# A change to a kernel

A Trainium2 kernel in raw Bass. Each change is traced through the code before it is run; then its result is given, and at the end why.

## The inputs

From the reference program:

~~~python
D_MODEL = 1024
BATCH = 1
SEQ = 256
DEPTH = 2
N_A_LAYERS = DEPTH // 2
N_B_LAYERS = DEPTH - N_A_LAYERS
S5_GROUP = 16
S5_GROUPS = D_MODEL // S5_GROUP
S5_STATE = 64
N_HEADS = 16
HEAD_DIM = D_MODEL // N_HEADS
MOBA_BLOCK = 256
MOBA_TOPK = 3
Q_CHUNK = 32
D_FF = 256 * ((8 * D_MODEL // 3 + 255) // 256)
EPS = 1e-6
NEG = -1e30
kernel_name = 'hybrid_s5_moba_macaron_yoco'
_drawn_inputs = setup_inputs
def setup_inputs(seed: int = 0) -> dict:
    key = jax.random.key(seed)
    ks = jax.random.split(key, 22)
    f32 = jnp.float32
    n_a, n_b = N_A_LAYERS, N_B_LAYERS
    G, P, GC = S5_GROUPS, S5_STATE, S5_GROUP
    def nrm(k, shape, scale):
        return jax.random.normal(k, shape, f32) * scale
    def gain(k, shape):
        return 1.0 + 0.02 * jax.random.normal(k, shape, f32)
    n_idx = jnp.arange(P, dtype=f32)
    return {
        'x': jax.random.normal(ks[0], (BATCH, SEQ, D_MODEL), f32),
        'ffn1_norm': gain(ks[1], (DEPTH, D_MODEL)),
        'ffn1_w_in': nrm(ks[2], (DEPTH, D_MODEL, 2 * D_FF), D_MODEL ** -0.5),
        'ffn1_w_out': nrm(ks[3], (DEPTH, D_FF, D_MODEL), D_FF ** -0.5),
        'mix_norm': gain(ks[4], (DEPTH, D_MODEL)),
        'ffn2_norm': gain(ks[5], (DEPTH, D_MODEL)),
        'ffn2_w_in': nrm(ks[6], (DEPTH, D_MODEL, 2 * D_FF), D_MODEL ** -0.5),
        'ffn2_w_out': nrm(ks[7], (DEPTH, D_FF, D_MODEL), D_FF ** -0.5),
        's5_a_re': -0.5 + 0.01 * jax.random.normal(ks[8], (n_a, G, P), f32),
        's5_a_im': math.pi * n_idx + 0.01 * jax.random.normal(ks[9], (n_a, G, P), f32),
        's5_b_re': nrm(ks[10], (n_a, G, P, GC), (2 * GC) ** -0.5),
        's5_b_im': nrm(ks[11], (n_a, G, P, GC), (2 * GC) ** -0.5),
        's5_c_re': nrm(ks[12], (n_a, G, GC, P), P ** -0.5),
        's5_c_im': nrm(ks[13], (n_a, G, GC, P), P ** -0.5),
        's5_d': nrm(ks[14], (n_a, D_MODEL), 1.0),
        's5_log_step': jax.random.uniform(ks[15], (n_a, G), f32, math.log(1e-3), math.log(1e-1)),
        's5_w_glu': nrm(ks[16], (n_a, D_MODEL, 2 * D_MODEL), D_MODEL ** -0.5),
        'kv_norm': gain(ks[17], (D_MODEL,)),
        'w_kv': nrm(ks[18], (D_MODEL, 2 * D_MODEL), D_MODEL ** -0.5),
        'w_q': nrm(ks[19], (n_b, D_MODEL, D_MODEL), D_MODEL ** -0.5),
        'w_o': nrm(ks[20], (n_b, D_MODEL, D_MODEL), D_MODEL ** -0.5),
        'final_norm': gain(ks[21], (D_MODEL,)),
    }
def setup_inputs(seed=0):
    import zlib
    import numpy as np
    out = dict(_drawn_inputs(seed))
    spreads = {}
    factors = {'ffn1_norm': 4.609,
     'mix_norm': 5.778,
     'ffn2_norm': 5.108,
     's5_a_re': 8.0,
     's5_b_re': 2.77,
     's5_b_im': 2.745,
     's5_c_re': 2.786,
     's5_c_im': 2.774,
     'kv_norm': 7.363,
     'final_norm': 2.751}
    for name, (base, spread) in spreads.items():
        noise = np.random.default_rng([zlib.crc32(name.encode()), seed]).standard_normal(out[name].shape)
        drawn = base * np.exp(spread * noise) if base else spread * noise
        out[name] = __import__('jax').numpy.asarray(drawn.astype(out[name].dtype))
    for name, factor in factors.items():
        out[name] = (out[name] * factor).astype(out[name].dtype)
    return out
~~~

## The kernel

This version passes the check below. Parts that the changes do not touch are left out, as marked.

~~~python
import math
from contextlib import ExitStack
import concourse.bass as bass
from concourse import mybir
ALU = mybir.AluOpType
ACT = mybir.ActivationFunctionType
F32 = mybir.dt.float32
F32R = mybir.dt.float32r
AX_X = mybir.AxisListType.X
P = 128
TOK = 256
TT = TOK // P
D = 1024
DT = D // P
FF = 2816
FT = FF // P
HEADS = 16
HD = D // HEADS
PAIRS = HEADS // 2
SW = P + TOK
EPS = 1e-6
S5_G, S5_J, S5_N = 64, 16, 64
GP = S5_G // 2
PPT = GP // DT
STEP = 4
CH = TOK // STEP
NB = 512
HB = NB // 2
KU = 2
UW = KU * NB
RAW = 6
WS = 4
LEAD = 3
SMALLS = 27
BD_STEPS = 11
NEG = -1e30
ROUND = 1.5 * 2.0 ** 23
TWO_PI = (6.28125, 0.0019350051879882812, 2.0 * math.pi - 6.28125 - 0.0019350051879882812)
PI_LOW = 3.1415925
PHASES = [
# ... lines 41 to 45 left out
WEIGHTS = ("in0", "out0", "glu", "in1", "out1", "k", "v", "in2", "out2", "q", "o", "in3", "out3")
X_OF = {2: [(2, 1)], 4: [(3, 0), (4, 1)], 8: [(5, 0)], 10: [(6, 0)]}
FINAL = 12
class Phase:
    def __init__(self, n, name, blocks, kt, xbuf):
        self.n, self.name, self.blocks, self.kt, self.xbuf = n, name, blocks, kt, xbuf
        self.upb = kt // KU
        self.units = blocks * self.upb
def plan():
    out, unit, block, drained, acts, hid, sq, xt, xs, kq = [], 0, 0, 0, 0, 0, 0, 0, 0, 0
# ... lines 56 to 58 left out
        p.drained0, p.kq0 = drained, kq
# ... lines 60 to 69 left out
def trunk(nc, io, out):
    phases = plan()
# ... lines 72 to 74 left out
    def sb(name, shape, dt=F32, where=None):
        return (where or ctx).enter_context(nc.sbuf_tensor(name, shape, dt))
    def sem(name):
        return ctx.enter_context(nc.semaphore(name))
    with ctx:
# ... lines 80 to 85 left out
        prod = sb("prod", [P, 2, TT, HB])
        act_out = sb("act_out", [P, TT, HB])
        ident = sb("ident", [P, P])
        gains = sb("gains", [P, 7, DT])
# ... lines 90 to 111 left out
            pr = sb("pr", [P, 2, 2, SW], F32, area)
            pt = sb("pt", [P, 2, 2, SW], F32, area)
        hid_hi = sb("hid_hi", [P, FT, TOK], F32R)
        hid_lo = sb("hid_lo", [P, FT, TOK], F32R)
# ... lines 116 to 133 left out
        q_sb = sb("q_sb", [P, DT, TOK])
        kq = sb("kq", [P, TT, NB])
        o_tok = sb("o_tok", [P, 2, TT, P])
        mn = sb("mn", [P, HEADS, TT])
        rsum = sb("rsum", [P, 2, 2 * TT])
        last_gain = sb("last_gain", [P, D])
        x_hi, x_lo = (x0_hi, x1_hi), (x0_lo, x1_lo)
        fin = sb("fin", [P, TT, D])
        ps = ctx.enter_context(nc.psum_tensor("ps", [P, 8, 512], F32))
        KT, TA, TB = 4, 6, 7
        HN_BANK = (4, 5, 6, 7)
        def bank(gb, tok):
            return 2 * ((gb + 1) % 2) + tok
        landed = [sem(f"landed{i}") for i in range(RAW)]
        hi_done = sem("hi_done")
        lo_done = sem("lo_done")
        unit_used = sem("unit_used")
        tok0_done = sem("tok0_done")
        drained = sem("drained")
        kq_drained = sem("kq_drained")
        act_ready = sem("act_ready")
        hid_turned = sem("hid_turned")
        hid_hi_done = sem("hid_hi_done")
        hid_ready = sem("hid_ready")
        x_in = [sem(f"x_in{c}") for c in range(DT // 2)]
        h_in = [sem(f"h_in{q}") for q in range(TT)]
# ... lines 160 to 165 left out
        h_turned = sem("h_turned")
        x_hi_done = sem("x_hi_done")
        x_ready = sem("x_ready")
        gain_in = sem("gain_in")
        s5_exp = sem("s5_exp")
# ... lines 171 to 188 left out
        kq_ready = sem("kq_ready")
# ... lines 190 to 206 left out
        bank_read = {}
# ... lines 208 to 222 left out
        turned = {nc_: i for i, nc_ in enumerate((n, c) for n in (2, 4, 8, 10) for c in range(DT // 2))}
        NORM = {0: 1, 5: 4, 6: 4, 7: 4, 3: 3, 9: 5, 11: 6}
# ... lines 225 to 227 left out
        def _(sp):
            def load(gu):
                p, v = units[gu]
                if gu >= RAW:
                    sp.wait_ge(lo_done, gu - RAW + 1)
                b, j = divmod(v, p.upb)
                sp.dma_start(raw[:, gu % RAW, :], io[WEIGHTS[p.n]][b, :, j * UW:j * UW + UW])\
                  .then_inc(landed[gu % RAW], 16)
            for c in range(DT // 2):
                sp.dma_start(xt[:, 2 * c:2 * c + 2, :], io["xt"][:, 2 * c:2 * c + 2, :])\
                  .then_inc(x_in[c], 16)
                load(c)
            for q in range(TT):
                sp.dma_start(h[:, q, :], io["x"][q, :, :]).then_inc(h_in[q], 16)
            for gu in range(DT // 2, len(units)):
                load(gu)
            for n in range(2):
                for q in range(TT):
                    cols = slice(NB * n, NB * n + NB)
                    sp.wait_ge(out_ready, TT * n + q + 1)
                    sp.dma_start(out[q, :, cols], fin[:, q, cols]).then_inc(out_sent, 16)
            sp.wait_ge(out_sent, 16 * 2 * TT)
        @block.gpsimd
        def _(pool):
            pool.memset(ident[:, :], 0.0).then_inc(pool_step, 1)
            pool.memset(mhalf[:, :], -0.5).then_inc(consts, 1)
            pool.wait_ge(pool_step, 1)
# ... lines 255 to 271 left out
            steps = [7]
            def link(ins):
                ins.then_inc(pool_step, 1)
                steps[0] += 1
                pool.wait_ge(pool_step, steps[0])
            def tt(o, a, b, op):
                link(pool.tensor_tensor(o, a, b, op))
            def ts(o, a, s1, s2, op0=ALU.mult, op1=ALU.add):
                link(pool.tensor_scalar(o, a, s1, s2, op0, op1))
            def inverse_rms(n):
                count, parts = sq_at[n]
                pool.wait_ge(sq_done, count)
                tt(ms[:, :], ss[:, :, 0], ss[:, :, 1], ALU.add)
                for c in range(2, parts):
                    tt(ms[:, :], ms[:, :], ss[:, :, c], ALU.add)
                ts(ms[:, :], ms[:, :], 1.0 / D, EPS)
                pool.tensor_tensor(rs[:, :], ms[:, :], mhalf[:, :], ALU.pow).then_inc(rs_ready, 1)
            (A_RE, A_IM, LS, DTM, XA, TH, KK, RR, COS, MAG, SIN, HALF, LR, LI, NR, DEN, FR, FI,
             T1, T2, PR, PI, QR, QI, MAG4, UR, UI) = range(27)
            def s(i):
                return sm[:, i, :]
            def cmul(o_r, o_i, a_r, a_i, b_r, b_i, t1, t2):
                tt(t1, a_r, b_r, ALU.mult)
                tt(t2, a_i, b_i, ALU.mult)
                tt(o_r, t1, t2, ALU.subtract)
                tt(t1, a_r, b_i, ALU.mult)
                tt(t2, a_i, b_r, ALU.mult)
                tt(o_i, t1, t2, ALU.add)
# ... lines 300 to 338 left out
            def wide(i):
                return s(i).unsqueeze(2).broadcast_to([P, GP, S5_J])
            def t(i):
                return tmp[:, i, :].rearrange("p (g j) -> p g j", j=S5_J)
# ... lines 343 to 358 left out
                def b(i):
                    return s(i).unsqueeze(2).broadcast_to([P, GP, w])
                def part(k):
                    a = tmp[:, 2 * k:2 * k + 2, :].rearrange("p a x -> p (a x)")[:, 0:GP * w]
                    return a.rearrange("p (g c) -> p g c", c=w)
# ... lines 364 to 369 left out
            made["s5"] = steps[0]
            pool.wait_ge(unit_used, phases[1].unit0 + phases[1].units)
            for d in range(DT):
                b = d % 2
# ... lines 374 to 406 left out
            inverse_rms(8)
            pool.wait_ge(unit_used, phases[8].unit0 + phases[8].units)
            for q0, c0, w in ((0, 0, P), (P, P, TOK)):
                pool.iota(dist[:, c0:c0 + w], [[1, w]], base=-q0, channel_multiplier=-1,
                          allow_small_or_imprecise_dtypes=True).then_inc(dist_ready, 1)
            pool.wait_ge(dist_ready, 2)
            for q0, c0, w in ((0, 0, P), (P, P, TOK)):
# ... lines 414 to 423 left out
        def _(act):
            act.dma_start(gains[:, :, :], io["gains"]).then_inc(par_in, 16)
            act.dma_start(skip[:, :], io["skip"]).then_inc(par_in, 16)
            act.dma_start(sm[:, 0, :], io["a_re"]).then_inc(s5_a_in, 16)
# ... lines 428 to 437 left out
            def split(gu):
                if gu >= len(units):
                    return
                act.wait_ge(landed[gu % RAW], 16 * (gu // RAW + 1))
                if gu >= WS:
                    act.wait_ge(unit_used, gu - WS + 1)
                act.activation(w_hi[:, gu % WS, :], raw[:, gu % RAW, :], ACT.Copy)\
                   .then_inc(hi_done, 1)
            def block_done(p, b, q):
                if q == 0:
                    act.wait_ge(tok0_done, p.block0 + b + 1)
                else:
                    act.wait_ge(unit_used, p.unit0 + (b + 1) * p.upb)
            def gate(p, b):
                for q in range(TT):
                    block_done(p, b, q)
                    if b == 0 and q == 0 and p.name == "in":
                        act.wait_ge(rs_ready, NORM[p.n])
                    if p.block0 + b > 0:
                        act.wait_ge(drained, p.drained0 + TT * (b - 1) + q + 1)
                    act.wait_ge(sq_done, tally["sq"])
                    if p.name == "in":
                        act.activation(act_out[:, q, :], ps[:, bank(p.block0 + b, q), 0:HB],
                                       ACT.Silu, scale=rs[:, q:q + 1]).then_inc(act_ready, 1)
                    else:
                        act.activation(act_out[:, q, :], ps[:, bank(p.block0 + b, q), HB:NB],
                                       ACT.Sigmoid).then_inc(act_ready, 1)
            def high_hidden(p, b):
                hb = p.hid0 + b
                act.wait_ge(hid_turned, hb + 1)
                act.activation(hid_hi[:, 2 * b:2 * b + 2, :].rearrange("p f x -> p (f x)"),
                               ps[:, KT + hb % 2, :], ACT.Copy).then_inc(hid_hi_done, 1)
            def squares(p, b, w):
                for q in range(TT):
                    act.wait_ge(drained, p.drained0 + TT * b + q + 1)
                    act.wait_ge(sq_done, tally["sq"])
                    tally["sq"] += 1
                    act.activation(act_out[:, q, :] if w == HB else
                                   act_out[:, :, :].rearrange("p q x -> p (q x)"),
                                   h[:, q, w * b:w * b + w], ACT.Square,
                                   accum_out=ss[:, q, b:b + 1]).then_inc(sq_done, 1)
            def high_x(n, c):
                act.wait_ge(h_turned, turned[n, c] + 1)
                for gain, buf in X_OF[n]:
                    for i in range(2):
                        d = 2 * c + i
                        act.activation(x_hi[buf][:, d, :],
                                       ps[:, TA + turned[n, c] % 2, i * TOK:i * TOK + TOK],
                                       ACT.Copy, scale=gains[:, gain, d:d + 1]).then_inc(x_hi_done, 1)
            def drain_kq(p, b):
                if b == 0:
                    act.wait_ge(rs_ready, NORM[p.n])
                for q in range(TT):
                    block_done(p, b, q)
                    if p.kq0 or b:
                        act.wait_ge(kq_turned, p.kq0 + TT * b)
                    act.activation(kq[:, q, :], ps[:, bank(p.block0 + b, q), :], ACT.Copy,
                                   scale=rs[:, q:q + 1]).then_inc(kq_drained, 1)
            def after(p, b, j):
                if p.name in ("in", "glu") and j == 0:
                    gate(p, b)
                if p.name == "in" and j == 2:
                    high_hidden(p, b)
                if p.name == "glu" and j == 1:
                    squares(p, b, HB)
                    high_x(p.n, b)
                if p.name in ("out", "o") and j == 0:
                    squares(p, b, NB)
                if p.n in (4, 8, 10) and j == 1:
                    for c in (2 * b, 2 * b + 1):
                        high_x(p.n, c)
                if p.name in ("k", "q") and j == 0:
                    drain_kq(p, b)
            def dense(n, chained=True):
                p = phases[n]
                for b in range(p.blocks):
                    for j in range(p.upb):
                        if b:
                            after(p, b - 1, j)
                        elif chained:
                            after(phases[n - 1], phases[n - 1].blocks - 1, j)
                        split(p.unit0 + b * p.upb + j + LEAD)
                        if n == 0 and b == 0 and j == 1:
                            s5_angles()
            def s5_angles():
                act.wait_ge(s5_small, 1)
                act.activation(sm[:, 9, :], sm[:, 4, :], ACT.Exp).then_inc(s5_exp, 1)
                act.activation(sm[:, 10, :], sm[:, 7, :], ACT.Sin).then_inc(s5_exp, 1)
                act.activation(sm[:, 11, :], sm[:, 7, :], ACT.Sin, scale=0.5).then_inc(s5_exp, 1)
            act.wait_ge(par_in, 32)
            for d in range(DT):
                if d % 2 == 0:
                    act.wait_ge(x_in[d // 2], 16)
                act.activation(x_hi[0][:, d, :], xt[:, d, :], ACT.Copy, scale=gains[:, 0, d:d + 1])\
                   .then_inc(x_hi_done, 1)
                if d == 1:
                    split(0)
# ... lines 535 to 551 left out
            def input_tile(d):
                act.wait_ge(hn_turned, d // 2 + 1)
                act.activation(u[:, d, :].rearrange("p (s c) -> p s c", c=CH),
                               ps[:, HN_BANK[d // 2], d % 2 * TOK:d % 2 * TOK + TOK]
                               .rearrange("p (c s) -> p s c", s=STEP),
                               ACT.Copy, scale=gains[:, 1, d:d + 1]).then_inc(u_ready, 1)
            def prep_copy(d):
                act.wait_ge(prep_done, d + 1)
                if d >= 2:
                    act.wait_ge(v_done, d - 1)
                for r, b in ((0, TA), (1, TB)):
                    act.activation(w2_t[:, d % 2, r, :, :].rearrange("p s x -> p (s x)"), ps[:, b, :],
                                   ACT.Copy).then_inc(prep_copied, 1)
            def k_copy(d):
                act.wait_ge(k_done, d + 1)
                if d >= 2:
                    act.wait_ge(y_done, d - 1)
                act.activation(k_t[:, d % 2, :, :].rearrange("p s x -> p (s x)"),
                               ps[:, TA, 0:P], ACT.Copy).then_inc(k_copied, 1)
            def gelu(d):
                act.wait_ge(y_done, d + 1)
                if d >= 2:
                    act.wait_ge(x_ready, DT + d - 1)
                act.activation(prod[:, 0, d % 2, :].rearrange("p (c s) -> p c s", s=STEP),
                               ps[:, 4 + d % 2, 0:TOK].rearrange("p (s c) -> p c s", c=CH),
                               ACT.Gelu_apprx_tanh).then_inc(z_ready, 1)
                act.wait_ge(z_ready, d + 1)
                act.activation(x_hi[0][:, d, :], prod[:, 0, d % 2, :], ACT.Copy).then_inc(x_hi_done, 1)
            prep_copy(0)
            for d in range(DT):
# ... lines 582 to 592 left out
            gelu(DT - 1)
            dense(2, False)
            dense(3)
            act.dma_start(last_gain[:, :], io["last_gain"].broadcast_to([P, D])).then_inc(gain_in, 16)
            for n in range(4, 10):
                dense(n)
            def exps(i):
                if i >= 2:
                    act.wait_ge(t_done, i - 1)
                for g in range(2):
                    for q, a, w in ((0, 0, P), (1, P, TOK)):
                        act.wait_ge(mn_ready, 4 * i + 2 * g + q + 1)
                        act.activation(pr[:, i % 2, g, a:a + w], sc[:, i % 2, g, a:a + w], ACT.Exp,
                                       scale=-1.0, bias=mn[:, 2 * i + g, q:q + 1]).then_inc(exp_done, 1)
            def pt_copy(i):
                act.wait_ge(t_done, i + 1)
                if i >= 2:
                    act.wait_ge(o_done, i - 1)
                for g in range(2):
                    act.activation(pt[:, i % 2, g, :], ps[:, 2 + g, 0:SW], ACT.Copy)\
                       .then_inc(pt_ready, 1)
            def high_o(i):
                act.wait_ge(o_turned, i + 1)
                act.activation(x_hi[1][:, i, :], ps[:, 5, 0:TOK], ACT.Copy).then_inc(x_hi_done, 1)
            exps(0)
            drain_kq(phases[9], 1)
            exps(1)
            for i in range(PAIRS + 2):
                if i < PAIRS:
                    pt_copy(i)
                if i + 2 < PAIRS:
                    exps(i + 2)
                if i >= 2:
                    high_o(i - 2)
            dense(10, False)
            dense(11)
            dense(12)
            squares(phases[12], 1, NB)
        @block.vector
        def _(dve):
            tally = {"x": 0, "step": 0}
            def link(ins):
                ins.then_inc(dve_step, 1)
                tally["step"] += 1
                dve.wait_ge(dve_step, tally["step"])
            def split(gu):
                if gu >= len(units):
                    return
                dve.wait_ge(hi_done, gu + 1)
                dve.tensor_tensor(w_lo[:, gu % WS, :], raw[:, gu % RAW, :],
                                  w_hi[:, gu % WS, :].bitcast(F32), ALU.subtract)\
                   .then_inc(lo_done, 1)
            def block_done(p, b, q):
                if q == 0:
                    dve.wait_ge(tok0_done, p.block0 + b + 1)
                else:
                    dve.wait_ge(unit_used, p.unit0 + (b + 1) * p.upb)
            def low_x(src, dst, d, gain=None):
                tally["x"] += 1
                dve.wait_ge(x_hi_done, tally["x"])
                if gain is None:
                    ins = dve.tensor_tensor(dst[1][:, d, :], src, dst[0][:, d, :].bitcast(F32),
                                            ALU.subtract)
                else:
                    ins = dve.scalar_tensor_tensor(dst[1][:, d, :], src, gains[:, gain, d:d + 1],
                                                   dst[0][:, d, :].bitcast(F32),
                                                   ALU.mult, ALU.subtract)
                ins.then_inc(x_ready, 1)
            def low_turned(n, c):
                dve.wait_ge(x_hi_done, tally["x"] + 2 * len(X_OF[n]))
                for gain, buf in X_OF[n]:
                    for i in range(2):
                        low_x(ps[:, TA + turned[n, c] % 2, i * TOK:i * TOK + TOK],
                              (x_hi[buf], x_lo[buf]), 2 * c + i, gain)
            def gated(p, b):
                for q in range(TT):
                    dve.wait_ge(act_ready, p.acts0 + TT * b + q + 1)
                    gb = p.block0 + b
                    if p.name == "in":
                        hb = p.hid0 + b
                        if hb >= 2:
                            dve.wait_ge(hid_turned, hb - 1)
                        dve.scalar_tensor_tensor(prod[:, hb % 2, q, :], ps[:, bank(gb, q), HB:NB],
                                                 rs[:, q:q + 1], act_out[:, q, :],
                                                 ALU.mult, ALU.mult).then_inc(drained, 1)
                    else:
                        cols = slice(HB * b, HB * b + HB)
                        link(dve.tensor_tensor(prod[:, 0, q, :], ps[:, bank(gb, q), 0:HB],
                                               act_out[:, q, :], ALU.mult))
                        dve.tensor_tensor(h[:, q, cols], h[:, q, cols], prod[:, 0, q, :], ALU.add)\
                           .then_inc(drained, 1)
            def low_hidden(p, b):
                hb = p.hid0 + b
                dve.wait_ge(hid_hi_done, hb + 1)
                dve.tensor_tensor(hid_lo[:, 2 * b:2 * b + 2, :].rearrange("p f x -> p (f x)"),
                                  ps[:, KT + hb % 2, :],
                                  hid_hi[:, 2 * b:2 * b + 2, :].rearrange("p f x -> p (f x)")
                                  .bitcast(F32), ALU.subtract).then_inc(hid_ready, 1)
            def residual(p, b):
                for q in range(TT):
                    block_done(p, b, q)
                    cols = slice(NB * b, NB * b + NB)
                    dve.scalar_tensor_tensor(h[:, q, cols], ps[:, bank(p.block0 + b, q), :],
                                             0.5 if p.name == "out" else 1.0, h[:, q, cols],
                                             ALU.mult, ALU.add).then_inc(drained, 1)
            def values(p, b):
                if b == 0:
                    dve.wait_ge(rs_ready, NORM[p.n])
                for q in range(TT):
                    block_done(p, b, q)
                    dve.tensor_scalar(v_sb[:, q, HEADS // 2 * b:HEADS // 2 * (b + 1), 0:HD],
                                      ps[:, bank(p.block0 + b, q), :]
                                      .rearrange("p (n x) -> p n x", x=HD),
                                      rs[:, q:q + 1], None, ALU.mult).then_inc(drained, 1)
            def turned_kq(p, b):
                for c in range(2):
                    t = p.kq0 + 2 * b + c
                    d = 4 * b + 2 * c
                    dve.wait_ge(kq_turned, t + 1)
                    dst = (k_sb if p.name == "k" else q_sb)[:, d:d + 2, :]
                    dve.tensor_scalar(dst.rearrange("p f x -> p (f x)"), ps[:, KT + c, :],
                                      1.0 if p.name == "k" else HD ** -0.5, None, ALU.mult)\
                       .then_inc(kq_ready, 1)
            def after(p, b, j):
                if p.name in ("in", "glu") and j == 0:
                    gated(p, b)
                if p.name == "in" and j == 2:
                    low_hidden(p, b)
                if p.name == "glu" and j == 1:
                    low_turned(p.n, b)
                if p.name in ("out", "o") and j == 0:
                    residual(p, b)
                if p.n in (4, 8, 10) and j == 1:
                    for c in (2 * b, 2 * b + 1):
                        low_turned(p.n, c)
                if p.name == "v" and j == 0:
                    values(p, b)
                if p.name in ("k", "q") and j == 1:
                    turned_kq(p, b)
            def score_banks(i):
                return (0, 1) if i % 2 else (6, 7)
            def bias_min(i):
                dve.wait_ge(s_done, i + 1)
# ... lines 736 to 738 left out
                for g in range(2):
                    n = 2 * i + g
                    for q, a, w in ((0, 0, P), (1, P, TOK)):
                        dve.tensor_tensor_reduce(out=sc[:, i % 2, g, a:a + w],
# ... lines 743 to 745 left out
                                                 accum_out=mn[:, n, q:q + 1]).then_inc(mn_ready, 1)
            def dense(n, chained=True):
                p = phases[n]
                for b in range(p.blocks):
                    for j in range(p.upb):
                        if b:
                            after(p, b - 1, j)
                        elif chained:
                            after(phases[n - 1], phases[n - 1].blocks - 1, j)
                        split(p.unit0 + b * p.upb + j + LEAD)
                        if n == 9 and b == 1 and j == 3:
                            bias_min(0)
# ... lines 758 to 771 left out
            for c in range(2):
                for q in range(TT):
                    dve.tensor_scalar(hn[:, q, NB * c:NB * c + NB], h[:, q, NB * c:NB * c + NB],
                                      rs[:, q:q + 1], None, ALU.mult).then_inc(hn_ready, 1)
            def table(t, d):
                return t[:, PPT * d:PPT * d + PPT, :].unsqueeze(2).broadcast_to([P, PPT, 2, CH])
            def wait_steps(n):
                tally["step"] += n
                dve.wait_ge(dve_step, tally["step"])
            def scan_tile(d):
# ... lines 782 to 792 left out
                dve.tensor_tensor(rot_in[:, :, 1, :], rot_a[:, :, 1, :], rot_b[:, :, 0, :],
                                  ALU.subtract).then_inc(dve_step, 1)
                wait_steps(2)
                dve.wait_ge(bd_ready, BD_STEPS * (d + 1))
# ... lines 797 to 808 left out
                dve.tensor_tensor(states[:, b, :, 0, :], rot_a[:, :, 0, :], rot_b[:, :, 1, :],
                                  ALU.subtract).then_inc(st_ready, 1)
                dve.tensor_tensor(states[:, b, :, 1, :], rot_a[:, :, 1, :], rot_b[:, :, 0, :],
                                  ALU.add).then_inc(st_ready, 1)
            def add_skip(d):
                dve.wait_ge(k_copied, d + 1)
                dve.scalar_tensor_tensor(k_t[:, d % 2, 0, :], eye[:, :], skip[:, d:d + 1],
                                         k_t[:, d % 2, 0, :], ALU.mult, ALU.add).then_inc(k_ready, 1)
            for d in range(DT + 2):
# ... lines 818 to 822 left out
                if d >= 2:
                    low_x(prod[:, 0, d % 2, :], (x_hi[0], x_lo[0]), d - 2)
            dense(2, False)
            for n in range(3, 10):
                dense(n)
            def normalise(i):
                dve.wait_ge(o_done, i + 1)
                if i >= 2:
                    dve.wait_ge(o_turned, i - 1)
                o = ps[:, 4, 0:2 * TT * (HD + 1)].rearrange("p (x c) -> p x c", c=HD + 1)
                link(dve.reciprocal(rsum[:, i % 2, :].unsqueeze(2), o[:, :, HD:HD + 1]))
                dve.tensor_tensor(o_tok[:, i % 2, :, :].rearrange("p q (g c) -> p (q g) c", g=2),
                                  o[:, :, 0:HD],
                                  rsum[:, i % 2, :].unsqueeze(2).broadcast_to([P, 2 * TT, HD]),
                                  ALU.mult).then_inc(o_ready, 1)
            bias_min(1)
            turned_kq(phases[9], 1)
            for i in range(PAIRS + 2):
                if i + 2 < PAIRS:
                    bias_min(i + 2)
                if 1 <= i <= PAIRS:
                    normalise(i - 1)
                if i >= 2:
                    low_x(ps[:, 5, 0:TOK], (x_hi[1], x_lo[1]), i - 2)
            dense(10, False)
            dense(11)
            dense(12)
            residual(phases[12], 1)
            dve.wait_ge(gain_in, 16)
            dve.wait_ge(rs_ready, 7)
            for n in range(2):
                for q in range(TT):
                    cols = slice(NB * n, NB * n + NB)
                    dve.scalar_tensor_tensor(fin[:, q, cols], h[:, q, cols], rs[:, q:q + 1],
                                             last_gain[:, cols], ALU.mult, ALU.mult)\
                       .then_inc(out_ready, 1)
        @block.tensor
        def _(pe):
            def mm(o, w, x, start, stop):
                return pe.matmul(o, w, x, start=start, stop=stop, skip_group_check=True)
            def turn_hidden(p, b):
                hb = p.hid0 + b
                pe.wait_ge(drained, p.drained0 + TT * (b + 1))
                if hb >= 2:
                    pe.wait_ge(hid_ready, hb - 1)
                if p.n == 7 and b < 2:
                    pe.wait_ge(kq_ready, 4)
                for f in range(2):
                    for q in range(TT):
                        last = pe.transpose(ps[:, KT + hb % 2, f * TOK + q * P:f * TOK + q * P + P],
                                            prod[:, hb % 2, q, f * P:f * P + P], ident[:, :])
                last.then_inc(hid_turned, 1)
            def turn_h(p, c):
                t = turned[p.n, c]
                if c >= 2 or p.n != 2:
                    before = (p.n, c - 2) if c >= 2 else ({4: 2, 8: 4, 10: 8}[p.n], c + 2)
                    pe.wait_ge(x_ready, bank_read[before])
                for i in range(2):
                    for q in range(TT):
                        d = 2 * c + i
                        last = pe.transpose(ps[:, TA + t % 2, i * TOK + q * P:i * TOK + q * P + P],
                                            h[:, q, d * P:d * P + P], ident[:, :])
                last.then_inc(h_turned, 1)
            def turn_kq(p, b):
                pe.wait_ge(kq_drained, p.kq0 + TT * (b + 1))
                for c in range(2):
                    t = p.kq0 + 2 * b + c
                    if t >= 2:
                        pe.wait_ge(kq_ready, t - 1)
                    for i in range(2):
                        for q in range(TT):
                            a = (2 * c + i) * P
                            last = pe.transpose(ps[:, KT + c, i * TOK + q * P:i * TOK + q * P + P],
                                                kq[:, q, a:a + P], ident[:, :])
                    last.then_inc(kq_turned, 1)
            def after(p, b, j):
                if p.name == "in" and j == 1:
                    turn_hidden(p, b)
                if p.name == "glu" and j == 0:
                    pe.wait_ge(drained, p.drained0 + TT * (b + 1))
                    turn_h(p, b)
                if p.n in (4, 8, 10) and j == 0:
                    pe.wait_ge(drained, p.drained0 + TT * (b + 1))
                    for c in (2 * b, 2 * b + 1):
                        turn_h(p, c)
                if p.name in ("k", "q") and j == 0:
                    turn_kq(p, b)
            def unit(p, b, j):
                gu = p.unit0 + b * p.upb + j
                gb = p.block0 + b
                hi, lo = (hid_hi, hid_lo) if p.name == "out" else (x_hi[p.xbuf], x_lo[p.xbuf])
                pe.wait_ge(lo_done, gu + 1)
                if p.name == "out" and b == 0:
                    pe.wait_ge(hid_ready, phases[p.n - 1].hid0 + j + 1)
                for q in range(TT):
                    if j == 0 and gb >= 2:
                        before, c = blocks[gb - 2]
                        if before.name in ("k", "q"):
                            pe.wait_ge(kq_drained, before.kq0 + TT * c + q + 1)
                        else:
                            pe.wait_ge(drained, before.drained0 + TT * c + q + 1)
                    o = ps[:, bank(gb, q), :]
                    for i in range(KU):
                        k = KU * j + i
                        if b == 0 and q == 0 and p.name not in ("out", "v"):
                            pe.wait_ge(x_ready, x_at[p.n, k])
                        x, xl = hi[:, k, q * P:q * P + P], lo[:, k, q * P:q * P + P]
                        a = slice(i * NB, i * NB + NB)
                        mm(o, x, w_hi[:, gu % WS, a], k == 0, False)
                        mm(o, x, w_lo[:, gu % WS, a], False, False)
                        last = mm(o, xl, w_hi[:, gu % WS, a], False, k == p.kt - 1)
                    if q == 0 and j == p.upb - 1:
                        last.then_inc(tok0_done, 1)
                last.then_inc(unit_used, 1)
            def dense(n, chained=True):
                p = phases[n]
                for b in range(p.blocks):
                    for j in range(p.upb):
                        unit(p, b, j)
                        if b:
                            after(p, b - 1, j)
                        elif chained:
                            after(phases[n - 1], phases[n - 1].blocks - 1, j)
                        if n == 9 and b == 1 and j >= 2:
                            scores(j - 2)
            def scores(i):
                pe.wait_ge(kq_ready, 4 + i // 2 + 1)
                if i == 1:
                    pe.wait_ge(kq_drained, phases[9].kq0 + TT)
                if i >= 2:
                    pe.wait_ge(mn_ready, 4 * (i - 1))
                for q, a, w in ((0, 0, P), (1, P, TOK)):
                    for g in range(2):
                        rows = slice(HD * g, HD * g + HD)
                        last = mm(ps[:, ((0, 1) if i % 2 else (6, 7))[g], a:a + w],
                                  q_sb[rows, i, q * P:q * P + P], k_sb[rows, i, 0:w], True, True)
                last.then_inc(s_done, 1)
            pe.wait_ge(consts, 2)
            dense(0, False)
            dense(1)
            def prepare(d):
# ... lines 964 to 970 left out
                for r, at in ((0, TA), (1, TB)):
                    for t in range(STEP):
                        last = pe.transpose(ps[:, at, t * P:t * P + P],
                                            w2_bd[:, b, r, t, :, :].rearrange("p g j -> p (g j)"),
                                            ident[:, :])
                last.then_inc(prep_done, 1)
            def prepare_k(d):
                b = d % 2
# ... lines 979 to 982 left out
                for g in range(PPT):
                    rows = slice(32 * g, 32 * g + 32)
                    for r in range(2):
                        last = mm(ps[rows, TA, 0:P], w2_bd[:, b, r, STEP - 1, g, :],
                                  c_bd[:, d % 3, r, g, 0:STEP, :].rearrange("p t j -> p (t j)"),
                                  r == 0, r == 1)
                last.then_inc(k_done, 1)
            def chunk_inputs(d):
                pe.wait_ge(prep_copied, 2 * d + 2)
                pe.wait_ge(u_ready, d + 1)
                if d >= 1:
                    pe.wait_ge(v_read, d)
                for r in range(2):
                    for t in range(STEP):
                        for g in range(PPT):
                            rows = slice(32 * g, 32 * g + 32)
                            last = mm(ps[:, g, r * CH:r * CH + CH], w2_t[rows, d % 2, r, t, :],
                                      u[rows, d, t * CH:t * CH + CH], t == 0, t == STEP - 1)
                last.then_inc(v_done, 1)
            def outputs(d):
                b = d % 2
# ... lines 1004 to 1014 left out
                for t in range(STEP):
                    for r in range(2):
                        for g in range(PPT):
                            rows = slice(32 * g, 32 * g + 32)
                            last = mm(ps[rows, 4 + b, t * CH + 1:t * CH + CH],
                                      c_bd[:, d % 3, r, g, t + 1, :],
                                      states[:, b, g, r, 0:CH - 1], False, r == 1)
                last.then_inc(y_done, 1)
            prepare(0)
            for d in range(DT):
# ... lines 1025 to 1027 left out
                for q in range(TT):
                    a = d % 2 * TOK + q * P
                    last = pe.transpose(ps[:, HN_BANK[d // 2], a:a + P], hn[:, q, d * P:d * P + P],
                                        ident[:, :])
                if d % 2:
                    last.then_inc(hn_turned, 1)
            chunk_inputs(0)
            prepare_k(0)
            prepare(1)
            prepare_k(1)
            for d in range(DT):
# ... lines 1039 to 1042 left out
                outputs(d)
                if d + 2 < DT:
                    prepare_k(d + 2)
            dense(2, False)
            for n in range(3, 10):
                dense(n)
            def turn_probs(i):
                pe.wait_ge(exp_done, 4 * (i + 1))
                if i == 0:
                    pe.wait_ge(kq_drained, phases[9].kq0 + 2 * TT)
                else:
                    pe.wait_ge(pt_ready, 2 * i)
                for g in range(2):
                    for a in range(3):
                        last = pe.transpose(ps[:, 2 + g, a * P:a * P + P],
                                            pr[:, i % 2, g, a * P:a * P + P], ident[:, :])
                last.then_inc(t_done, 1)
            def head_output(i):
                pe.wait_ge(pt_ready, 2 * (i + 1))
                if i == 0:
                    pe.wait_ge(kq_ready, 8)
                    pe.wait_ge(v_ones, 1)
                else:
                    pe.wait_ge(o_ready, i)
                for g in range(2):
                    for q in range(TT):
                        a = (2 * q + g) * (HD + 1)
                        for c in range(q + 1):
                            last = mm(ps[:, 4, a:a + HD + 1], pt[:, i % 2, g, (q + c) * P:(q + c + 1) * P],
                                      v_sb[:, c, 2 * i + g, :], c == 0, c == q)
                last.then_inc(o_done, 1)
            def turn_output(i):
                pe.wait_ge(o_ready, i + 1)
                if i == 0:
                    pe.wait_ge(kq_ready, 8)
                else:
                    pe.wait_ge(x_ready, x_at[10, i - 1])
                for q in range(TT):
                    last = pe.transpose(ps[:, 5, q * P:q * P + P], o_tok[:, i % 2, q, :], ident[:, :])
                last.then_inc(o_turned, 1)
            turn_kq(phases[9], 1)
            for i in range(PAIRS + 2):
                if i + 2 < PAIRS:
                    scores(i + 2)
                if i < PAIRS:
                    turn_probs(i)
                if 1 <= i <= PAIRS:
                    head_output(i - 1)
                if i >= 2:
                    turn_output(i - 2)
            dense(10, False)
            dense(11)
            dense(12)
def kernel(**inputs):
# ... lines 1097 to 1100 left out
    x = {k: _np.asarray(v) for k, v in inputs.items()}
    def stream(w, halves):
        r, c = w.shape
        if halves:
            w = w.reshape(r // P, P, 2, c // NB, HB).transpose(3, 1, 0, 2, 4)
        else:
            w = w.reshape(r // P, P, c // NB, NB).transpose(2, 1, 0, 3)
        return _np.ascontiguousarray(w.reshape(w.shape[0], P, -1))
    def tiles(v):
        return _np.ascontiguousarray(_np.moveaxis(v.reshape(v.shape[:-1] + (DT, P)), -1, 0))
    def states(v):
        v = v.reshape((GP, 2 * S5_N) + v.shape[2:])
        return _np.ascontiguousarray(_np.moveaxis(v, 1, 0).reshape(P, -1))
# ... lines 1114 to 1116 left out
        "gains": tiles(_np.stack([x["ffn1_norm"][0], x["mix_norm"][0], x["ffn2_norm"][0],
                                  x["kv_norm"], x["ffn1_norm"][1], x["mix_norm"][1],
                                  x["ffn2_norm"][1]])),
# ... lines 1120 to 1134 left out
    io = {k: nc.dram_tensor(f"in_{k}", a.shape, _mybir.dt.from_np(a.dtype), kind="ExternalInput").ap()
          for k, a in arrays.items()}
    out = nc.dram_tensor("out_x", (TT, P, D), F32, kind="ExternalOutput").ap()
# ... lines 1138 to 1142 left out
~~~

## The check

Each version is built for the chip and then run in the instruction-level simulator with its race detector on. The run must end, and the outputs must be finite and agree with the reference within bounds. A version can fail by a data race, a semaphore race, a deadlock, NaN or inf, wrong values, a read of memory that it has not written, or a refusal by the build. The simulator fills memory that was never written with NaN and refuses most reads of bytes that still belong to an earlier tile.

## Change 1, to the kernel above

~~~diff
--- before.py
+++ after.py
@@ -8,6 +8,7 @@
 F32R = mybir.dt.float32r
 AX_X = mybir.AxisListType.X
 P = 128
+HP = P // 2
 TOK = 256
 TT = TOK // P
 D = 1024
@@ -144,6 +145,13 @@
         HN_BANK = (4, 5, 6, 7)
         def bank(gb, tok):
             return 2 * ((gb + 1) % 2) + tok
+        PAIR = (4, 6)
+        def kq_pair(p, b, c):
+            return 2 if p.name == "q" and (b, c) == (1, 1) else PAIR[c]
+        def halves(a):
+            return a.rearrange("p (b h x) -> p b h x", h=2, x=HP)
+        def turned_halves(at, col, w):
+            return ps[:, at:at + 2, col:col + w].rearrange("p h (b x) -> p b h x", x=HP)
         landed = [sem(f"landed{i}") for i in range(RAW)]
         hi_done = sem("hi_done")
         lo_done = sem("lo_done")
@@ -465,8 +473,9 @@
             def high_hidden(p, b):
                 hb = p.hid0 + b
                 act.wait_ge(hid_turned, hb + 1)
-                act.activation(hid_hi[:, 2 * b:2 * b + 2, :].rearrange("p f x -> p (f x)"),
-                               ps[:, KT + hb % 2, :], ACT.Copy).then_inc(hid_hi_done, 1)
+                act.activation(halves(hid_hi[:, 2 * b:2 * b + 2, :].rearrange("p f x -> p (f x)")),
+                               turned_halves(PAIR[hb % 2], 0, HB), ACT.Copy)\
+                   .then_inc(hid_hi_done, 1)
             def squares(p, b, w):
                 for q in range(TT):
                     act.wait_ge(drained, p.drained0 + TT * b + q + 1)
@@ -481,8 +490,8 @@
                 for gain, buf in X_OF[n]:
                     for i in range(2):
                         d = 2 * c + i
-                        act.activation(x_hi[buf][:, d, :],
-                                       ps[:, TA + turned[n, c] % 2, i * TOK:i * TOK + TOK],
+                        act.activation(halves(x_hi[buf][:, d, :]),
+                                       turned_halves(PAIR[turned[n, c] % 2], P * i, P),
                                        ACT.Copy, scale=gains[:, gain, d:d + 1]).then_inc(x_hi_done, 1)
             def drain_kq(p, b):
                 if b == 0:
@@ -609,7 +618,8 @@
                 if i >= 2:
                     act.wait_ge(o_done, i - 1)
                 for g in range(2):
-                    act.activation(pt[:, i % 2, g, :], ps[:, 2 + g, 0:SW], ACT.Copy)\
+                    act.activation(halves(pt[:, i % 2, g, :]), turned_halves(2, SW // 2 * g, SW // 2),
+                                   ACT.Copy)\
                        .then_inc(pt_ready, 1)
             def high_o(i):
                 act.wait_ge(o_turned, i + 1)
@@ -647,23 +657,28 @@
                     dve.wait_ge(tok0_done, p.block0 + b + 1)
                 else:
                     dve.wait_ge(unit_used, p.unit0 + (b + 1) * p.upb)
-            def low_x(src, dst, d, gain=None):
+            def low_x(src, dst, d, gain=None, by_halves=False):
                 tally["x"] += 1
                 dve.wait_ge(x_hi_done, tally["x"])
+                lo, hi = dst[1][:, d, :], dst[0][:, d, :].bitcast(F32)
+                if by_halves:
+                    lo, hi = halves(lo), halves(hi)
                 if gain is None:
-                    ins = dve.tensor_tensor(dst[1][:, d, :], src, dst[0][:, d, :].bitcast(F32),
-                                            ALU.subtract)
+                    ins = dve.tensor_tensor(lo, src, hi, ALU.subtract)
+                elif by_halves:
+                    for q in range(TT):
+                        ins = dve.scalar_tensor_tensor(lo[:, q], src[:, q], gains[:, gain, d:d + 1],
+                                                       hi[:, q], ALU.mult, ALU.subtract)
                 else:
-                    ins = dve.scalar_tensor_tensor(dst[1][:, d, :], src, gains[:, gain, d:d + 1],
-                                                   dst[0][:, d, :].bitcast(F32),
+                    ins = dve.scalar_tensor_tensor(lo, src, gains[:, gain, d:d + 1], hi,
                                                    ALU.mult, ALU.subtract)
                 ins.then_inc(x_ready, 1)
             def low_turned(n, c):
                 dve.wait_ge(x_hi_done, tally["x"] + 2 * len(X_OF[n]))
                 for gain, buf in X_OF[n]:
                     for i in range(2):
-                        low_x(ps[:, TA + turned[n, c] % 2, i * TOK:i * TOK + TOK],
-                              (x_hi[buf], x_lo[buf]), 2 * c + i, gain)
+                        low_x(turned_halves(PAIR[turned[n, c] % 2], P * i, P),
+                              (x_hi[buf], x_lo[buf]), 2 * c + i, gain, True)
             def gated(p, b):
                 for q in range(TT):
                     dve.wait_ge(act_ready, p.acts0 + TT * b + q + 1)
@@ -684,10 +699,10 @@
             def low_hidden(p, b):
                 hb = p.hid0 + b
                 dve.wait_ge(hid_hi_done, hb + 1)
-                dve.tensor_tensor(hid_lo[:, 2 * b:2 * b + 2, :].rearrange("p f x -> p (f x)"),
-                                  ps[:, KT + hb % 2, :],
-                                  hid_hi[:, 2 * b:2 * b + 2, :].rearrange("p f x -> p (f x)")
-                                  .bitcast(F32), ALU.subtract).then_inc(hid_ready, 1)
+                dve.tensor_tensor(halves(hid_lo[:, 2 * b:2 * b + 2, :].rearrange("p f x -> p (f x)")),
+                                  turned_halves(PAIR[hb % 2], 0, HB),
+                                  halves(hid_hi[:, 2 * b:2 * b + 2, :].rearrange("p f x -> p (f x)")
+                                         .bitcast(F32)), ALU.subtract).then_inc(hid_ready, 1)
             def residual(p, b):
                 for q in range(TT):
                     block_done(p, b, q)
@@ -710,7 +725,8 @@
                     d = 4 * b + 2 * c
                     dve.wait_ge(kq_turned, t + 1)
                     dst = (k_sb if p.name == "k" else q_sb)[:, d:d + 2, :]
-                    dve.tensor_scalar(dst.rearrange("p f x -> p (f x)"), ps[:, KT + c, :],
+                    dve.tensor_scalar(halves(dst.rearrange("p f x -> p (f x)")),
+                                      turned_halves(kq_pair(p, b, c), 0, HB),
                                       1.0 if p.name == "k" else HD ** -0.5, None, ALU.mult)\
                        .then_inc(kq_ready, 1)
             def after(p, b, j):
@@ -860,6 +876,11 @@
         def _(pe):
             def mm(o, w, x, start, stop):
                 return pe.matmul(o, w, x, start=start, stop=stop, skip_group_check=True)
+            def turn(at, col, src):
+                for r in range(2):
+                    rows = slice(HP * r, HP * r + HP)
+                    last = pe.transpose(ps[:, at + r, col:col + HP], src[rows, :], ident[rows, rows])
+                return last
             def turn_hidden(p, b):
                 hb = p.hid0 + b
                 pe.wait_ge(drained, p.drained0 + TT * (b + 1))
@@ -869,8 +890,8 @@
                     pe.wait_ge(kq_ready, 4)
                 for f in range(2):
                     for q in range(TT):
-                        last = pe.transpose(ps[:, KT + hb % 2, f * TOK + q * P:f * TOK + q * P + P],
-                                            prod[:, hb % 2, q, f * P:f * P + P], ident[:, :])
+                        last = turn(PAIR[hb % 2], (2 * f + q) * HP,
+                                    prod[:, hb % 2, q, f * P:f * P + P])
                 last.then_inc(hid_turned, 1)
             def turn_h(p, c):
                 t = turned[p.n, c]
@@ -880,8 +901,7 @@
                 for i in range(2):
                     for q in range(TT):
                         d = 2 * c + i
-                        last = pe.transpose(ps[:, TA + t % 2, i * TOK + q * P:i * TOK + q * P + P],
-                                            h[:, q, d * P:d * P + P], ident[:, :])
+                        last = turn(PAIR[t % 2], (2 * i + q) * HP, h[:, q, d * P:d * P + P])
                 last.then_inc(h_turned, 1)
             def turn_kq(p, b):
                 pe.wait_ge(kq_drained, p.kq0 + TT * (b + 1))
@@ -889,11 +909,12 @@
                     t = p.kq0 + 2 * b + c
                     if t >= 2:
                         pe.wait_ge(kq_ready, t - 1)
+                    if p.name == "k" and b == 0:
+                        pe.wait_ge(x_ready, bank_read[4, c + 2])
                     for i in range(2):
                         for q in range(TT):
                             a = (2 * c + i) * P
-                            last = pe.transpose(ps[:, KT + c, i * TOK + q * P:i * TOK + q * P + P],
-                                                kq[:, q, a:a + P], ident[:, :])
+                            last = turn(kq_pair(p, b, c), (2 * i + q) * HP, kq[:, q, a:a + P])
                     last.then_inc(kq_turned, 1)
             def after(p, b, j):
                 if p.name == "in" and j == 1:
@@ -946,7 +967,7 @@
                         if n == 9 and b == 1 and j >= 2:
                             scores(j - 2)
             def scores(i):
-                pe.wait_ge(kq_ready, 4 + i // 2 + 1)
+                pe.wait_ge(kq_ready, 6 if i == 0 else 4 + i // 2 + 1)
                 if i == 1:
                     pe.wait_ge(kq_drained, phases[9].kq0 + TT)
                 if i >= 2:
@@ -1049,13 +1070,12 @@
             def turn_probs(i):
                 pe.wait_ge(exp_done, 4 * (i + 1))
                 if i == 0:
-                    pe.wait_ge(kq_drained, phases[9].kq0 + 2 * TT)
+                    pe.wait_ge(kq_ready, 8)
                 else:
                     pe.wait_ge(pt_ready, 2 * i)
                 for g in range(2):
                     for a in range(3):
-                        last = pe.transpose(ps[:, 2 + g, a * P:a * P + P],
-                                            pr[:, i % 2, g, a * P:a * P + P], ident[:, :])
+                        last = turn(2, SW // 2 * g + a * HP, pr[:, i % 2, g, a * P:a * P + P])
                 last.then_inc(t_done, 1)
             def head_output(i):
                 pe.wait_ge(pt_ready, 2 * (i + 1))
~~~

### Trace

1. The diff, hunk by hunk.
 - `HP` = 64 is defined.
 - `PAIR` = (4, 6), `kq_pair`, `halves` and `turned_halves` are added; `turned_halves` is the PSUM view over two banks.
 - `high_hidden`, `high_x` and `pt_copy` (ACT) read bank pairs.
 - `low_x` gains `by_halves` (two DVE instructions, one `x_ready` increment); `low_turned`, `low_hidden` and `turned_kq` read pairs.
 - `turn` on PE: two 64-row transposes into banks `at` and `at + 1`; used in `turn_hidden`, `turn_h`, `turn_kq` and `turn_probs`.
 - New or changed waits: `x_ready` in `turn_kq`, `kq_ready` 6 in `scores(0)`, `kq_ready` 8 in `turn_probs(0)`.

2. Does one `turn` produce the same data? `pe.transpose(ps[:, at + r, col:col + HP], src[rows, :], ident[rows, rows])` has 64 contraction rows, 128 output partitions and 64 columns. The diagonal block `ident[64:128, 64:128]` is an identity on the same partitions as the source, and out = in.T @ identity gives [128, 64]. `ident` is made before `consts`, awaited at the head of PE.

3. Layout. Hidden: token q*128 + r*64 + x of feature tile f lands in bank at+r, column (2f+q)*64 + x, at most 255. The view "p h (b x) -> p b h x" has b = 2f+q, h = r. The destination offset b*128 + h*64 + x equals f*256 + q*128 + r*64 + x, which is right. For `turn_h`, i=1, q=1 goes to column 192, and the reader starts at P*i = 128 with b = q. For `turn_probs`, g=1, a=2 goes to column 320..383; the reader takes 192..383 with b = a. `turn_kq` matches the hidden form. The layouts agree.

4. Two row tiles now run near each other. The Trainium skill (PSUM) says different row tiles must not write one bank at the same time. Rows 0-63 always write `at`, rows 64-127 always `at + 1`, and `at` is 2, 4 or 6. `scores` likewise sends g=0 to 0 or 6 and g=1 to 1 or 7. No bank receives both half tiles; the remaining writers there, `head_output` and `turn_output`, contract over all 128 rows.

5. Operand legality. The views have three free dims (4, 2, 64) at most. `tensor_tensor`, with one PSUM input, takes 3-D patterns per the Trainium skill (DVE scalar operands); `scalar_tensor_tensor` gets `src[:, q]`, only two free dims. The Trainium skill (Advanced details) allows one instruction to read several PSUM banks. Starts are 4-byte aligned. Gains stay [P, 1].

6. `low_x` with halves: q=0 carries no increment, q=1 does. Can `x_ready` rise with q=0 unfinished? Both are on VectorE, whose queue is strict FIFO; both have the same size and sources, and neither reads the other's output. The increment belongs to the second, which runs behind the first in the pipe. How the detector treats a silent predecessor is a residual doubt; the count itself stays one per tile, so `x_at` and `bank_read` still match.

7. Banks 4-7 are now shared by hidden, h, k/q and attention turns. Blocks per phase: 11, 2, 4, 11, 2, 2, 2, 11, 2, 2, 2, 11, 2, so hidden starts at hb = 0, 11, 22, 33. Phase 0: hb=0 uses 4,5; hb=1 uses 6,7; hb=2 waits `hid_ready` ≥ 1, the reader of hb=0. ACT finished first, since `low_hidden` waits on `hid_hi_done`. After it, hb=9 lies in 6,7, where `prepare(0)` writes. PE passed `hid_ready` up to 11 in `unit` of phase 1 block 0, so it was read.

8. Phase 2: `turn_h(2, 0)` now writes 4,5, last holding S5 outputs read by `gelu`. It follows the units of block 0, which wait `x_ready` for all eight tiles; each low part follows its `gelu` read. t=2 and t=3 wait `bank_read` of t=0 and t=1, the same pairs. Phase 3: hb=11 writes 6,7 after `unit(3, 0, 3)`, which awaited tile 7 and hence the reads of t=3 and t=2. Closed.

9. Phase 4: `turn_h(4, 0)` comes after block 0, whose units awaited all hidden of phase 3. t=6 and t=7 wait on t=4 and t=5. Phase 5: `turn_kq(k, 0)` writes pairs 4 and 6, which held t=6 and t=7. Units of k only cover one of the two buffers in `X_OF[4]`, so is the second buffer's read still open? `pe.wait_ge(x_ready, bank_read[4, c + 2])` addresses exactly t=6 for c=0 and t=7 for c=1. DVE does those reads at phase 5 block 0, j=1, before splitting unit (1, 0), so no cycle arises. How `bank_read` is filled is left out, but `turn_h` uses it for the same guard.

10. k block 1: t=2 waits `kq_ready` 1, t=3 waits 2, the same pairs. Phase 7: b<2 waits `kq_ready` 4, covering hb=22 (4,5) and hb=23 (6,7). Phase 8 turns follow all hidden. Phase 9 block 0 (t=4, 5) follows units that awaited tile 7 of phase 8; `X_OF[8]` has one buffer, so t=10 and t=11 are read.

11. `scores(0)` writes 6,7, where q t=5 lies. `kq_ready` is 4 after k, 5 after t=4, 6 after t=5; the new wait of 6 closes it. DVE does `turned_kq(q, 0)` at block 1, j=1, before `bias_min(0)` at j=3, so it does not depend on the score. `scores(1)` uses banks 0,1.

12. q block 1: t=6 goes to 4,5 after `kq_ready` 5; t=7 goes to 2,3 by `kq_pair`, since 6,7 hold scores. Block gb = 48 sat in 2*((49) % 2) = 2 and 3; `kq_drained` ≥ 8 shows both halves copied. `turn_probs(0)` then overwrites 2,3 after `kq_ready` 8. DVE reaches that via `bias_min(1)`, whose scores PE issued in phase 9, and `turned_kq(q, 1)`; ACT's `drain_kq` needs `exps(0)`, fed by `bias_min(0)`, and work that PE issued in phase 9. No cycle. The dropped `kq_drained` wait is implied by `turn_kq`.

13. Middle pair: `turn_probs(3)` waits `pt_ready` 6, both copies of i=2; each copy spans both banks, and the next write follows both. Bank 4 in `head_output(0)` and bank 5 in `turn_output(0)` wait `kq_ready` 8, after t=6 was read.

14. Phase 10: t=12 writes 4,5 after units awaited `x_at[10, 7]`, so bank 5 is read; bank 4 was read before `o_ready` 8, awaited by `turn_output(7)`. 6,7 held `scores(6)`, read before `exp_done` for i=6. Phase 11: hb=33 follows tile 7 of phase 10. ACT and DVE never hold one pair together: `low_turned` awaits every `x_hi_done` of the chunk first.

15. Forecast: no fault was found. The riskiest new access is k's turn into banks still read for the second buffer, closed by `pe.wait_ge(x_ready, bank_read[4, c + 2])`; next is t=7 in banks 2,3, closed by `kq_ready` 8. The silent first half in `low_x` leaves a small doubt. A pass is expected.

Verdict before the run: it passes the check (chance of passing: 80 in 100).

### Result

The version passed the check. It also gave the right result on a Trainium2 chip.

## Why change 1 passed

A near version failed with a data race:

~~~text
PsumBankConflict: PSUM bank conflict (core 0): Activation READ(ps) and the earlier PE WRITE(ps) both use PSUM bank 6, partitions 0-31, and nothing orders them: the earlier instruction is PE instruction #2663 and engine Activation is only synchronized with PE instructions through #2656.
Prior Instruction I-7620 :  PE Matmult out=[dt.float32@ps_set+3520:[[4096, 128], [1, 64]]] in=[dt.float32@ident_set:[[128, 64], [1, 64]], dt.float32@h_set+1408:[[2048, 64], [1, 128]]] start_tensor_calc=True stop_tensor_calc=True is_transpose=True tile_size=(64, 128) tile_position=(0, 0) 
[cut]
~~~

From that version to this one (the hunks that bear on the fault; 10 others are left out):

~~~diff
--- before.py
+++ after.py
@@ -146,4 +146,7 @@
         def bank(gb, tok):
             return 2 * ((gb + 1) % 2) + tok
+        PAIR = (4, 6)
+        def kq_pair(p, b, c):
+            return 2 if p.name == "q" and (b, c) == (1, 1) else PAIR[c]
         def halves(a):
             return a.rearrange("p (b h x) -> p b h x", h=2, x=HP)
@@ -489,5 +492,5 @@
                         d = 2 * c + i
                         act.activation(halves(x_hi[buf][:, d, :]),
-                                       turned_halves(TA, HB * (turned[n, c] % 2) + P * i, P),
+                                       turned_halves(PAIR[turned[n, c] % 2], P * i, P),
                                        ACT.Copy, scale=gains[:, gain, d:d + 1]).then_inc(x_hi_done, 1)
             def drain_kq(p, b):
@@ -675,5 +678,5 @@
                 for gain, buf in X_OF[n]:
                     for i in range(2):
-                        low_x(turned_halves(TA, HB * (turned[n, c] % 2) + P * i, P),
+                        low_x(turned_halves(PAIR[turned[n, c] % 2], P * i, P),
                               (x_hi[buf], x_lo[buf]), 2 * c + i, gain, True)
             def gated(p, b):
@@ -899,5 +902,5 @@
                     for q in range(TT):
                         d = 2 * c + i
-                        last = turn(TA, HB * (t % 2) + (2 * i + q) * HP, h[:, q, d * P:d * P + P])
+                        last = turn(PAIR[t % 2], (2 * i + q) * HP, h[:, q, d * P:d * P + P])
                 last.then_inc(h_turned, 1)
             def turn_kq(p, b):
~~~

The weak place is the pair of chunks that `after` turns back to back in phases 4, 8 and 10: `for c in (2 * b, 2 * b + 1)`. While ACT reads chunk c, PE already writes chunk c+1. `turn_h` waits only for chunk t-2 (`bank_read[before]`), so chunks t and t+1 must sit in different banks. `PAIR[t % 2]` does that: 4,5 for even t, 6,7 for odd t.

The near version used `turn(TA, HB * (t % 2) + ...)`, so both chunks lay in banks 6 and 7, in different columns. Its message fits exactly. ps+3520 is bank 6, column 448 = 256 + 3*64. h+1408 is q=1, d=3, so c=1, t odd. #2663 is the seventh of that chunk's eight transposes. ACT was ordered only through #2656, which fits the last transpose of c=0. The reader is likely `high_x(n, 0)`, and the phase likely 4; the cut message prints neither.

The deciding rule is in the message and the Trainium skill (PSUM): two engines may not be in one bank and quadrant at once, even at disjoint columns.

Using 4 to 7 as pairs makes other users share banks; `kq_pair`, `kq_ready` 6 and 8, and the `x_ready` wait keep those apart.

The trace in hindsight. Steps 7 to 9 decided it: alternating pairs, each rewritten only after the t-2 read. The trace never asked outright about t+1 written while t is read, though its pair numbers close that.

Step 4 is false in "the remaining writers there, `head_output` and `turn_output`, contract over all 128 rows": `chunk_inputs` also writes banks 2 and 3, from 32-row slices, `unit` writes 2 and 3 as well, and `prepare` writes 6 and 7.

Step 14 is false in "ACT and DVE never hold one pair together": `high_o` reads bank 5 while `normalise` may read bank 4; the banks differ, so no collision.

The pass settles step 6's doubt about the silent first half. Steps 8, 9, 10 and 14 rest on `x_at` and `bank_read`, whose filling is left out.

To carry over. When a change packs two alternating PSUM buffers, or splits one across two banks, check that the buffer PE writes next shares no bank and quadrant with the one ACT or DVE still reads; disjoint columns do not help.
